# A change to a kernel

A Trainium2 kernel in raw Bass for eight cores. Each change is traced through the code before it is run; then its result is given, and at the end why.

## The inputs

From the reference program:

~~~python
D_MODEL = 2048
BATCH = 2
SEQ = 4096
DEPTH = 1
HEAD_DIM = 128
HEADS_PER_GROUP = 8
DILATED_GROUPS = ((128, 1), (512, 4), (2048, 16))
N_ATTN_GROUPS = len(DILATED_GROUPS)
ATTN_QKV = N_ATTN_GROUPS * HEADS_PER_GROUP * HEAD_DIM
ATTN_OUT = HEADS_PER_GROUP * HEAD_DIM
BLK = 128
ROPE_THETA = 500000.0
ROT_DIM = HEAD_DIM // 4
POOL_SIZES = (2, 4, 8, 16)
POOL_WIDTH = D_MODEL // 2
POOL_GROUP = POOL_WIDTH // len(POOL_SIZES)
IN_COLS = 3 * ATTN_QKV + ATTN_OUT + 2 * POOL_WIDTH + 2 * D_MODEL
NORM_EPS = 1e-6
kernel_name = "hybrid_dilated_attn_pool_gated_merge"
def setup_inputs(seed: int = 0) -> dict:
    key = jax.random.key(seed)
    ks = jax.random.split(key, 12)
    f = jnp.float32
    x = jax.random.normal(ks[0], (BATCH, SEQ, D_MODEL), f)
    norm_gain = 1.0 + 0.02 * jax.random.normal(ks[1], (D_MODEL,), f)
    w_in = jax.random.normal(ks[2], (D_MODEL, IN_COLS), f) * D_MODEL ** -0.5
    b_gates = 0.02 * jax.random.normal(ks[3], (2 * D_MODEL,), f)
    q_norm_gain = 1.0 + 0.02 * jax.random.normal(ks[4], (HEAD_DIM,), f)
    k_norm_gain = 1.0 + 0.02 * jax.random.normal(ks[5], (HEAD_DIM,), f)
    pool_maps = jax.random.normal(ks[6], (len(POOL_SIZES), POOL_GROUP, POOL_GROUP), f) * POOL_GROUP ** -0.5
    pool_scale = 1.0 + 0.1 * jax.random.normal(ks[7], (POOL_WIDTH,), f)
    w_branch_attn = jax.random.normal(ks[8], (ATTN_OUT, D_MODEL), f) * ATTN_OUT ** -0.5
    w_branch_pool = jax.random.normal(ks[9], (POOL_WIDTH, D_MODEL), f) * POOL_WIDTH ** -0.5
    w_out = jax.random.normal(ks[10], (D_MODEL, D_MODEL), f) * D_MODEL ** -0.5
    return {"x": x, "norm_gain": norm_gain, "w_in": w_in, "b_gates": b_gates,
            "q_norm_gain": q_norm_gain, "k_norm_gain": k_norm_gain,
            "pool_maps": pool_maps, "pool_scale": pool_scale,
            "w_branch_attn": w_branch_attn, "w_branch_pool": w_branch_pool, "w_out": w_out}
~~~

## The kernel

This version passes the check below. Parts that the changes do not touch are left out, as marked.

~~~python
import numpy as np
import concourse.bass as bass
import concourse.mybir as mybir
from concourse.bass_utils import run_bass_kernel_spmd
F32 = mybir.dt.float32
BF16 = mybir.dt.bfloat16
AF = mybir.ActivationFunctionType
ALU = mybir.AluOpType
D = 2048
KC = 16
TOWN = 1024
THALO = 2048
NTOK = TOWN + THALO
SEQ = 4096
EPS = 1e-6
NHEAD = 8
SQ128 = float(np.sqrt(128.0))
PRE = 16
CQ, CK, CV, CZA, CU, CZP, CG = 0, 3072, 6144, 9216, 10240, 11264, 12288
C_QG, C_KG, C_PS, C_BG, C_IC = 0, 1, 2, 10, 42
NCST = 42 + 64
M_A, M_B, M_C = 0, 512, 1024
NMSK = 1536
T_G = (0, 1152, 2688)
NTAB = 1152 + 1536 + 3072
class Buf:
    __slots__ = ("name", "w", "r")
    def __init__(self, name):
        self.name = name
        self.w = None
        self.r = {}
class Op:
    __slots__ = ("eng", "fn", "deps", "signal", "semval", "key", "seq", "isdma", "end")
class Sched:
    ENGS = ("pe", "act", "dve", "pool", "sp")
    def __init__(self, nc, sems):
        self.nc = nc
        self.sems = sems
        self.streams = {e: [] for e in self.ENGS}
        self.seqctr = {k: 0 for k in sems}
        self.semcnt = {k: 0 for k in sems}
        self.waited = {e: {k: 0 for k in sems} for e in self.ENGS}
        self.T = {e: 0.0 for e in self.ENGS}
        self.chan = {e: 0.0 for e in self.ENGS}
    def op(self, eng, fn, reads=(), writes=(), dsem=None, cost=0.2, kb=0, behind=()):
        o = Op()
        o.eng = eng
        o.fn = fn
        o.signal = False
        o.semval = None
        o.isdma = dsem is not None
        o.key = dsem if dsem is not None else eng
        o.seq = self.seqctr[o.key]
        self.seqctr[o.key] += 1
        deps = {}
        def add(d):
            if d is None or d is o:
                return
            cur = deps.get(d.key)
            if cur is None or cur.seq < d.seq:
                deps[d.key] = d
        for b in behind:
            add(b.w)
        for b in reads:
            add(b.w)
        for b in writes:
            add(b.w)
            for d in b.r.values():
                add(d)
        for b in reads:
            b.r[o.key] = o
        for b in writes:
            b.w = o
            b.r = {}
        o.deps = deps
        at = self.T[eng]
        for d in deps.values():
            if not (d.eng == "pe" and eng == "pe"):
                at = max(at, d.end + 0.1)
        if o.isdma:
            self.T[eng] = at + 0.1
            self.chan[eng] = max(self.chan[eng], at + 1.5) + kb / (270.0 if kb >= 1024 else 540.0)
            o.end = self.chan[eng] + 0.7
        else:
            self.T[eng] = at + cost
            o.end = at + cost + (0.25 if eng == "pe" else 0.05)
        self.streams[eng].append(o)
        return o
    def ready_at(self, reads, writes):
        at = 0.0
        for b in reads:
            if b.w is not None and b.w.key != "pe":
                at = max(at, b.w.end)
        for b in writes:
            if b.w is not None and b.w.key != "pe":
                at = max(at, b.w.end)
            for d in b.r.values():
                if d.key != "pe":
                    at = max(at, d.end)
        return at
    def emit(self):
# ... lines 102 to 104 left out
        for e in self.ENGS:
            for o in streams[e]:
# ... lines 107 to 111 left out
                for d in o.deps.values():
                    if d.eng == "pe" and o.eng == "pe" and not d.isdma:
                        continue
                    d.signal = True
# ... lines 116 to 125 left out
        def run(ename, eng):
            w = waited[ename]
            for o in streams[ename]:
                for k, d in o.deps.items():
                    if d.eng == "pe" and ename == "pe" and not d.isdma:
                        continue
                    if w[k] < d.semval:
# ... lines 133 to 141 left out
        with nc.Block() as block:
            @block.tensor
            def _(t):
                run("pe", t)
            @block.scalar
            def _(a):
                run("act", a)
            @block.vector
            def _(v):
                run("dve", v)
            @block.gpsimd
            def _(g):
                run("pool", g)
            @block.sync
            def _(s):
                run("sp", s)
class Ring:
    def __init__(self, tiles, name):
        self.t = tiles
        self.n = len(tiles)
        self.B = [Buf(f"{name}{i}") for i in range(self.n)]
        self.ctr = 0
        self.owner = [None] * self.n
    def next_free(self):
        return self.owner[self.ctr % self.n] is None
    def next_owner(self):
        return self.owner[self.ctr % self.n]
    def take(self, owner):
        i = self.ctr % self.n
        self.ctr += 1
        self.owner[i] = owner
        return i
    def free(self, i):
        self.owner[i] = None
class Cond:
    __slots__ = ("reads", "writes", "rings", "after", "heavy")
    def __init__(self, reads=(), writes=(), rings=(), after=(), heavy=0.0):
        self.heavy = heavy
        self.reads = reads
        self.writes = writes
        self.rings = rings
        self.after = after
class Task:
    def __init__(self, gen_fn):
        self.done = False
        self.cond = None
        self.gen = gen_fn(self)
class Tasks:
    MARGIN = 0.6
    def __init__(self, S):
        self.S = S
        self.live = []
    def spawn(self, gen_fn):
        t = Task(gen_fn)
        self.live.append(t)
        self.step(t)
        return t
    def step(self, t):
        try:
            t.cond = next(t.gen)
        except StopIteration:
            t.done = True
            self.live.remove(t)
    def when(self, t):
        c = t.cond
        at = self.S.ready_at(c.reads, c.writes) + self.MARGIN
        for r in c.rings:
            i = r.ctr % r.n
            at = max(at, self.S.ready_at((), (r.B[i],)) + self.MARGIN)
        return at
    def can(self, t):
        c = t.cond
        return all(a.done for a in c.after) and all(r.next_free() for r in c.rings)
    def ready(self, t):
        return self.can(t) and self.when(t) <= self.S.T["pe"]
    def force(self, t):
        c = t.cond
        for a in c.after:
            self.finish(a)
        for r in c.rings:
            while not r.next_free():
                self.force(r.next_owner())
        self.step(t)
    def finish(self, t):
        while not t.done:
            self.force(t)
    def acquire(self, ring):
        while not ring.next_free():
            self.force(ring.next_owner())
    def pump(self, n=2):
        T = self.S.T
        for _ in range(n):
            for t in self.live:
                if not t.cond.heavy and self.ready(t):
                    self.step(t)
                    break
            else:
                late = max(T["dve"], T["act"]) - T["pe"]
                for t in self.live:
                    if t.cond.heavy and late <= t.cond.heavy and self.ready(t):
                        self.step(t)
                        break
                else:
                    return
    def drain(self, which=None):
        def left():
            return [t for t in self.live if which is None or t in which]
        while left():
            ls = [t for t in left() if self.can(t)]
            if ls:
                t = min(ls, key=lambda x: self.when(x))
                self.step(t)
            else:
                self.force(left()[0])
def build_program(debug=False):
    nc = bass.Bass("TRN2", target_bir_lowering=False)
    xh = nc.dram_tensor("xh", [NTOK, D], F32, kind="ExternalInput").ap()
    w_in = nc.dram_tensor("w_in", [128 * 128, KC * 128], F32, kind="ExternalInput").ap()
    w_y = nc.dram_tensor("w_y", [16 * 128, 16 * 128], F32, kind="ExternalInput").ap()
    w_out = nc.dram_tensor("w_out", [4 * 128, KC * 512], F32, kind="ExternalInput").ap()
    pmaps = nc.dram_tensor("pmaps", [128, 8 * 256], F32, kind="ExternalInput").ap()
    gain = nc.dram_tensor("gain", [128, D], F32, kind="ExternalInput").ap()
    cst_d = nc.dram_tensor("cst", [128, NCST], F32, kind="ExternalInput").ap()
    idn_d = nc.dram_tensor("idn", [128, 128], F32, kind="ExternalInput").ap()
    msk_d = nc.dram_tensor("msk", [128, NMSK], F32, kind="ExternalInput").ap()
    tab_d = nc.dram_tensor("tab", [64, NTAB], F32, kind="ExternalInput").ap()
    out_d = nc.dram_tensor("out", [TOWN, D], F32, kind="ExternalOutput").ap()
    pt_d = nc.dram_tensor("pt_spill", [128, 8 * TOWN], BF16, kind="Internal").ap()
    from contextlib import ExitStack
    es = ExitStack()
    with es:
        base = ((int(nc.sbuf_base) + 63) // 64) * 64
        limit = int(nc.sbuf_top)
        pos = [base]
        def place(name, shape, dt, at=None):
            n = 1
            for s in shape[1:]:
                n *= s
            nbytes = n * (4 if dt == F32 else 2)
            if at is None:
                at = pos[0]
                pos[0] += ((nbytes + 31) // 32) * 32
                assert pos[0] <= limit, (name, pos[0], limit)
            assert at + nbytes <= limit, (name, at, nbytes, limit)
            return nc.alloc_sbuf_tensor_at("s_" + name, shape, dt, offset=at)
        class Zone:
            def __init__(self, at, size):
                self.at, self.end = at, at + size
            def put(self, name, shape, dt):
                n = 1
                for s in shape[1:]:
                    n *= s
                nbytes = n * (4 if dt == F32 else 2)
                t = place(name, shape, dt, at=self.at)
                self.at += ((nbytes + 31) // 32) * 32
                assert self.at <= self.end, (name, self.at, self.end)
                return t
        hTo = place("hTo", [128, KC, PRE + TOWN], BF16)
        hTo_at = pos[0] - KC * (PRE + TOWN) * 2
        hTh_at = pos[0]
        hTh = place("hTh", [128, KC, THALO], BF16)
        aT_at = pos[0]
        aT = place("aT", [128, NHEAD, TOWN], BF16)
        zs_t = [place(f"zs{i}", [128, TOWN], F32, at=aT_at + 4 * TOWN * 2 + i * TOWN * 4) for i in range(2)]
        NW = 4
        wr = place("wr", [128, NW, KC, 128], BF16)
        mskb = place("mskb", [128, NMSK], BF16)
        ident = place("ident", [128, 128], BF16)
        tab_at = pos[0]
        tab = place("tab", [64, NTAB], BF16)
        cst = place("cst", [128, NCST], F32)
        ones = place("ones", [128, 128], BF16)
        halfb = place("halfb", [128, 32], F32)
        stat = place("stat", [128, 3 * 24], F32)
        dfix = place("dfix", [128, 16], F32)
        sq_t = [place(f"sq{i}", [128, 512], BF16) for i in range(2)]
        rr_t = [place(f"rr{i}", [128, 512], F32) for i in range(2)]
        R_at = pos[0]
        R_size = limit - R_at
        zA = Zone(R_at, R_size)
        xt_t = [zA.put(f"xt{i}", [128, D], F32) for i in range(3)]
        xn_t = [zA.put(f"xn{i}", [128, D], BF16) for i in range(2)]
        gb = zA.put("gb", [128, D], F32)
        UW = PRE + TOWN
        uext0 = [zA.put(f"ua{i}", [128, UW], F32) for i in range(2)]
        zM = Zone(tab_at, NTAB * 2)
        pm = zM.put("pm", [128, 8, 256], BF16)
        uext1 = [zA.put("ub0", [128, UW], F32), zM.put("ub1", [128, UW], F32)]
        ptr_t = [zA.put(f"pt{i}", [128, TOWN], BF16) for i in range(2)]
        zB = Zone(R_at, R_size)
        vS2 = zB.put("vSc", [128, 24, 256], BF16)
        vS1 = zB.put("vSb", [128, 12, 256], BF16)
        kS = [None, None]
        qS = [None, None]
        rot_t = [None, None]
        kS[1] = zB.put("kS1", [128, 3072], BF16)
        qS[1] = zB.put("qS1", [128, 1024], BF16)
        rot_t[1] = zB.put("rot1", [64, 1024], BF16)
        E_t = [zB.put(f"E{i}", [128, 512], BF16) for i in range(3)]
        kS[0] = zB.put("kS0", [128, 3072], BF16)
        qS[0] = zB.put("qS0", [128, 1024], BF16)
        ND_t = [zB.put(f"ND{i}", [128, 2, TOWN], F32) for i in range(2)]
        rot_t[0] = zB.put("rot0", [64, 1024], BF16)
        vS_t = [vS1, vS2]
        zC = Zone(R_at, R_size)
        mT = zC.put("mT", [128, KC, TOWN], BF16)
        wo = [None] * 4
        wo[0] = zC.put("wo0", [128, KC, 512], BF16)
        zH = Zone(hTh_at, KC * THALO * 2)
        pT = zH.put("pT", [128, 8, TOWN], BF16)
        tg_at = zH.at
        tga_t = [zH.put(f"tga{i}", [128, TOWN], F32) for i in range(3)]
        tgp_t = [zH.put(f"tgp{i}", [128, TOWN], F32) for i in range(3)]
        wo[1] = zH.put("wo1", [128, KC, 512], BF16)
        zT = Zone(tg_at, 6 * TOWN * 4)
        xr_t = [zT.put(f"xr{i}", [128, 512], F32) for i in range(4)]
        ob_t = [zT.put(f"ob{i}", [128, 512], F32) for i in range(4)]
        wo[2] = place("wo2", [128, KC, 512], BF16, at=hTh_at)
        wo[3] = place("wo3", [128, KC, 512], BF16, at=hTo_at)
        def psb(name):
            return es.enter_context(nc.psum_tensor("p_" + name, [128, 512], F32))
        pp_t = [psb(f"pp{i}") for i in range(3)]
        pS = psb("pS")
        psc_t = [psb(f"psc{i}") for i in range(2)]
        pnd_t = [psb(f"pnd{i}") for i in range(2)]
        semnames = (["pe", "act", "dve", "pool", "sp"] + [f"dw{i}" for i in range(NW)]
                    + [f"dx{i}" for i in range(4)] + [f"dc{i}" for i in range(8)] + [f"dp{i}" for i in range(3)]
                    + [f"drot{i}" for i in range(4)] + [f"dwo{i}" for i in range(4)]
                    + [f"dr{i}" for i in range(4)] + [f"do{i}" for i in range(4)])
        sems = {k: es.enter_context(nc.semaphore("s_" + k)) for k in semnames}
        S = Sched(nc, sems)
        TK = Tasks(S)
        B_hO = [Buf(f"hO{i}") for i in range(9)]
        B_hH = [Buf(f"hH{i}") for i in range(16)]
        B_aT = [Buf(f"aT{h}") for h in range(NHEAD)]
        B_wr = [Buf(f"wr{i}") for i in range(NW)]
        B_msk, B_id, B_tab, B_cst, B_ones, B_halfb = (Buf("msk"), Buf("id"), Buf("tab"), Buf("cst"), Buf("ones"),
                                                      Buf("halfb"))
        pp = Ring(pp_t, "pp")
        psc = Ring(psc_t, "psc")
        pnd = Ring(pnd_t, "pnd")
        B_pS = Buf("pS")
        sq = Ring(sq_t, "sq")
        rr = Ring(rr_t, "rr")
        def inherit(new, olds):
            for o in olds:
                for d in [o.w] + list(o.r.values()):
                    if d is None:
                        continue
                    cur = new.r.get(d.key)
                    if cur is None or cur.seq < d.seq:
                        new.r[d.key] = d
        def mm(out, lhsT, rhs, start, stop, n, reads, writes):
            S.op("pe", lambda t: t.matmul(out, lhsT=lhsT, rhs=rhs, start=start, stop=stop),
                 reads=reads, writes=writes, cost=n / 2400.0 + 0.0025)
        def act(out, in_, func, n, reads, writes, **kw):
            S.op("act", lambda a: a.activation(out=out, in_=in_, func=func, **kw), reads=reads, writes=writes,
                 cost=0.18 + n * 0.00085)
        def acopy(out, in_, n, reads, writes):
            S.op("act", lambda a: a.copy(out=out, in_=in_), reads=reads, writes=writes, cost=0.17 + n * 0.00083)
        def tt(out, in0, in1, op, n, reads, writes, cost=None):
            S.op("dve", lambda v: v.tensor_tensor(out=out, in0=in0, in1=in1, op=op), reads=reads, writes=writes,
                 cost=cost if cost is not None else 0.16 + n * 0.00105)
        def stt(out, in0, scalar, in1, op0, op1, n, reads, writes, cost=None):
            S.op("dve", lambda v: v.scalar_tensor_tensor(out=out, in0=in0, scalar=scalar, in1=in1, op0=op0, op1=op1),
                 reads=reads, writes=writes, cost=cost if cost is not None else 0.16 + n * 0.00105)
        wctr = [0]
        def load_w(src, row0, behind=()):
            i = wctr[0] % NW
            wctr[0] += 1
            S.op("pool", lambda g: g.dma_start(out=wr[:, i], in_=src[row0:row0 + 128, :].rearrange(
                "p (k c) -> p k c", k=KC)), behind=behind, writes=[B_wr[i]], dsem=f"dw{i}", kb=1024)
            return i
        def load_wblock(col0, behind=()):
            return load_w(w_in, col0, behind)
        S.op("pool", lambda g: g.dma_start(out=ident[:], in_=idn_d), writes=[B_id], dsem="dc0", kb=64)
        B_gb = Buf("gb")
        S.op("act", lambda a: a.dma_start(out=cst[:], in_=cst_d), writes=[B_cst], dsem="dc2", kb=53)
        S.op("dve", lambda v: v.memset(ones[:], 1.0), writes=[B_ones])
        B_stat0 = Buf("stat")
        S.op("dve", lambda v: v.memset(stat[:], 0.0), writes=[B_stat0])
        tiles = [("o", i) for i in range(9)] + [("h", i) for i in (14, 13, 12)] + [("h", i) for i in range(12)]
        xt = Ring(xt_t, "xt")
        xn = Ring(xn_t, "xn")
        B_st = [Buf(f"st{j}") for j in range(24)]
        loaded = {}
        def issue_x(j):
            wh, ti = tiles[j]
            i = xt.take("x")
            loaded[j] = i
            if wh == "o" and ti == 8:
                inherit(B_x8, [xt.B[i]])
                S.op("sp", lambda s: s.dma_start(out=xt_t[i][0:16, :], in_=xh[NTOK - 16:NTOK, :]),
                     writes=[xt.B[i]], dsem=f"dx{i}", kb=128)
                S.op("sp", lambda s: s.dma_start(out=xt_t[i][16:128, :], in_=xh[THALO - 128:THALO - 16, :]),
                     writes=[B_x8], dsem="dx3", kb=896)
                return
            row = ti * 128 if wh == "h" else THALO - PRE + ti * 128
            S.op("sp", lambda s: s.dma_start(out=xt_t[i][:], in_=xh[row:row + 128, :]),
                 writes=[xt.B[i]], dsem=f"dx{i}", kb=1024)
        B_x8 = Buf("x8")
        issue_x(0)
        S.op("sp", lambda s: s.dma_start(out=gb[:], in_=gain), writes=[B_gb], dsem="dc1", kb=1024)
        issue_x(1)
        issue_x(2)
        w01 = [load_wblock(CU, [B_gb]), load_wblock(CU + 128, [xt.B[loaded[1]]])]
        XLATE = 4.0
        tile_task = {}
        tp_t = [p[:, :].bitcast(BF16) for p in pnd_t]
        def x_task(j):
            wh, ti = tiles[j]
            own = wh == "o"
            x8 = [B_x8] if own and ti == 8 else []
            def gen(me):
                yield Cond(after=[tile_front[j - 1]] if j else [])
                xi = loaded[j]
                c0 = 3 * j
                yield Cond(reads=[xt.B[xi]] + x8, rings=[xn], heavy=0.0 if own else XLATE)
                ni = xn.take(me)
                S.op("act", lambda a: a.activation(out=xn_t[ni][:], in_=xt_t[xi][:], func=AF.Square,
                                                   accum_out=stat[:, c0:c0 + 1]),
                     reads=[xt.B[xi], B_stat0] + x8, writes=[xn.B[ni], B_st[j]], cost=2.1)
                act(stat[:, c0 + 1:c0 + 2], stat[:, c0:c0 + 1], AF.Ln, 1, [B_st[j]], [B_st[j]], bias=float(D * EPS))
                act(stat[:, c0 + 2:c0 + 3], stat[:, c0 + 1:c0 + 2], AF.Exp, 1, [B_st[j]], [B_st[j]], scale=-0.5,
                    bias=float(0.5 * np.log(D)))
                stt(xn_t[ni][:], xt_t[xi][:], stat[:, c0 + 2:c0 + 3], gb[:], ALU.mult, ALU.mult, 2048,
                    [xt.B[xi], B_st[j], B_gb] + x8, [xn.B[ni]], cost=2.35)
                xt.free(xi)
                tile_front[j].done = True
                if j + 3 < 24:
                    if x8:
                        inherit(xt.B[xi], x8)
                    issue_x(j + 3)
                for half in range(2):
                    yield Cond(reads=[xn.B[ni], B_id], rings=[pnd], heavy=0.0 if own else XLATE)
                    pi = pnd.take(me)
                    for k8 in range(8):
                        kc = half * 8 + k8
                        S.op("pe", lambda t, kc=kc, k8=k8, pi=pi: t.transpose(
                            tp_t[pi][:, k8 * 128:(k8 + 1) * 128], xn_t[ni][:, kc * 128:(kc + 1) * 128], ident[:]),
                            reads=[xn.B[ni], B_id], writes=[pnd.B[pi]], cost=0.056)
                    ks = slice(half * 8, half * 8 + 8)
                    i_ap = tp_t[pi].rearrange("p (k c) -> p k c", c=128)
                    if not own:
                        parts = [(hTh[:, ks, ti * 128:ti * 128 + 128], i_ap, 1024, B_hH[ti])]
                    elif ti < 8:
                        parts = [(hTo[:, ks, ti * 128:ti * 128 + 128], i_ap, 1024, B_hO[ti])]
                    else:
                        parts = [(hTo[:, ks, TOWN:TOWN + PRE], i_ap[:, :, 0:16], 128, B_hO[8]),
                                 (hTh[:, ks, THALO - 128:THALO - 16], i_ap[:, :, 16:128], 896, B_hH[15])]
                    on_act = half == 0 and (not own or ti % 2 == 1)
                    for (o_ap, p_ap, n, bd) in parts:
                        if on_act:
                            acopy(o_ap, p_ap, n, [pnd.B[pi]], [bd])
                        else:
                            S.op("dve", lambda v, o_ap=o_ap, p_ap=p_ap: v.tensor_copy(out=o_ap, in_=p_ap),
                                 reads=[pnd.B[pi]], writes=[bd], cost=0.1 + n * 0.00058)
                    pnd.free(pi)
                xn.free(ni)
                if own and ti == 0:
                    acopy(hTh[:, :, THALO - PRE:THALO], hTo[:, :, 0:PRE], 256, [B_hO[0]], [B_hH[15]])
            return gen
        class Flag:
            def __init__(self):
                self.done = False
        tile_front = [Flag() for _ in range(24)]
        order_of = {t: j for j, t in enumerate(tiles)}
        xorder = []
        def need_tiles(keys):
            for j in sorted(order_of[k] for k in keys):
                while not tile_task[j].done:
                    ok = [t for t in xorder[:j + 1] if not t.done and TK.can(t)]
                    if ok:
                        TK.step(min(ok, key=lambda t: TK.when(t)))
                    else:
                        live = [t for t in xorder if not t.done]
                        TK.acquire(live[0].cond.rings[0])
        for j in range(24):
            t = TK.spawn(x_task(j))
            tile_task[j] = t
            xorder.append(t)
        B_pm = Buf("pm")
        def own_reads(lo, hi):
            return [B_hO[i] for i in range(lo // 128, (hi + 127) // 128)]
        def own_tiles(lo, hi):
            return [("o", i) for i in range(lo // 128, (hi + 127) // 128)]
        def project(wi, mov, n, hreads, me="main"):
            TK.acquire(pp)
            i = pp.take(me)
            for kc in range(KC):
                mm(pp_t[i][:, 0:n], wr[:, wi, kc, :], mov(kc), kc == 0, kc == KC - 1, n,
                   [B_wr[wi]] + hreads, [pp.B[i]])
                if kc % 4 == 3:
                    TK.pump()
            return i
        def proj_own(wi, lo, n):
            need_tiles(own_tiles(lo, lo + n))
            return project(wi, lambda kc: hTo[:, kc, lo:lo + n], n, own_reads(lo, lo + n))
        B_ua = [Buf("ua0"), Buf("ua1")]
        B_ub = [Buf("ub0"), Buf("ub1")]
        B_dfix = Buf("dfix")
        ptr = Ring(ptr_t, "pt")
        B_ptd = Buf("ptd")
        dT, B_dT = aT, B_aT
        msk_loaded = [False]
        def u_group(blk, wi, lo, n):
            i = proj_own(wi, lo, n)
            acopy(uext0[blk % 2][:, lo:lo + n], pp_t[i][:, 0:n], n, [pp.B[i]], [B_ua[blk % 2]])
            pp.free(i)
        def u_block(blk):
            wi = load_wblock(CU + blk * 128)
            for (lo, n) in ((0, 347), (347, 347), (694, 346)):
                u_group(blk, wi, lo, n)
            u_pool(blk)
        def u_pool(blk):
            gq = blk // 2
            ksz = 2 ** (gq + 1)
            ub = blk % 2
            u0, Bu0 = uext0[ub], B_ua[ub]
            cur, Bc = u0, Bu0
            sh = 1
            for step in range(gq + 1):
                nx, Bn = uext1[step % 2], B_ub[step % 2]
                lo = 2 * sh - 1
                tt(nx[:, lo:UW], cur[:, lo:UW], cur[:, lo - sh:UW - sh], ALU.add, UW - lo, [Bc], [Bn])
                cur, Bc = nx, Bn
                sh *= 2
            stt(dT[:, blk, :], cur[:, PRE:UW], 1.0 / ksz, u0[:, PRE:UW], ALU.mult, ALU.subtract, 1024,
                [Bc, Bu0], [B_dT[blk]])
            tt(dfix[:], cur[:, PRE:PRE + 16], cst[:, C_IC + 16 * gq:C_IC + 16 * gq + 16], ALU.mult, 16,
               [Bc, B_cst], [B_dfix])
            tt(dT[:, blk, 0:16], dfix[:], u0[:, PRE:PRE + 16], ALU.subtract, 16, [B_dfix, Bu0], [B_dT[blk]])
        def silu(i, ri):
            act(rr_t[ri][:], pp_t[i][:], AF.Exp, 512, [pp.B[i]], [rr.B[ri]], scale=-1.0)
            act(rr_t[ri][:], rr_t[ri][:], AF.Ln, 512, [rr.B[ri]], [rr.B[ri]], bias=1.0)
            act(rr_t[ri][:], rr_t[ri][:], AF.Exp, 512, [rr.B[ri]], [rr.B[ri]], scale=-1.0)
        def pool_map(eb2, m, pi_, s_ap, Bs):
            gq, half = eb2 // 2, eb2 % 2
            si = psc.take("map")
            for k2 in range(2):
                mm(psc_t[si][:], pm[:, 2 * gq + k2, 128 * half:128 * half + 128],
                   dT[:, 2 * gq + k2, 512 * m:512 * m + 512], k2 == 0, k2 == 1, 512,
                   [B_pm, B_dT[2 * gq + k2]], [psc.B[si]])
            stt(ptr_t[pi_][:, 512 * m:512 * m + 512], psc_t[si][:], cst[:, C_PS + eb2:C_PS + eb2 + 1],
                s_ap, ALU.mult, ALU.mult, 512, [psc.B[si], Bs, B_cst], [ptr.B[pi_]])
            psc.free(si)
            if m == 1:
                S.op("sp", lambda s: s.dma_start(out=pt_d[:, eb2 * TOWN:(eb2 + 1) * TOWN], in_=ptr_t[pi_][:]),
                     reads=[ptr.B[pi_]], writes=[B_ptd], dsem="dp0", kb=256)
                ptr.free(pi_)
        B_zs = [Buf("zs0"), Buf("zs1")]
        def z_early(eb2, wi, m):
            i = proj_own(wi, PRE + 512 * m, 512)
            TK.acquire(rr)
            ri = rr.take("main")
            silu(i, ri)
            tt(zs_t[eb2][:, 512 * m:512 * m + 512], pp_t[i][:], rr_t[ri][:], ALU.mult, 512, [pp.B[i], rr.B[ri]],
               [B_zs[eb2]])
            rr.free(ri)
            pp.free(i)
        def map_early(eb2):
            TK.acquire(ptr)
            pi_ = ptr.take("main")
            def gen(me):
                for m in range(2):
                    yield Cond(reads=[B_pm, B_dT[0], B_dT[1], B_zs[eb2]], rings=[psc])
                    pool_map(eb2, m, pi_, zs_t[eb2][:, 512 * m:512 * m + 512], B_zs[eb2])
            t = TK.spawn(gen)
            ptr.owner[pi_] = None if t.done else t
            early.append(t)
        early = []
        def zp_block(eb2):
            gq = eb2 // 2
            wi = load_wblock(CZP + eb2 * 128)
            pi_ = None
            for m in range(2):
                i = proj_own(wi, PRE + 512 * m, 512)
                if m == 0:
                    TK.acquire(ptr)
                    pi_ = ptr.take("main")
                def gen(me, i=i, m=m, pi_=pi_):
                    yield Cond(rings=[rr])
                    ri = rr.take(me)
                    silu(i, ri)
                    tt(rr_t[ri][:], pp_t[i][:], rr_t[ri][:], ALU.mult, 512, [pp.B[i], rr.B[ri]], [rr.B[ri]])
                    pp.free(i)
                    yield Cond(reads=[B_pm, B_dT[2 * gq], B_dT[2 * gq + 1]], rings=[psc])
                    pool_map(eb2, m, pi_, rr_t[ri][:], rr.B[ri])
                    rr.free(ri)
                t = TK.spawn(gen)
                pp.owner[i] = None if t.done else t
                ptr.owner[pi_] = None if t.done else t
        for j in range(9):
            need_tiles([("o", j)])
            if j == 3 or j == 4:
                w01.append(load_wblock(CZP + (j - 3) * 128, [xt.B[loaded[j]]]))
            if j:
                for blk in range(2):
                    u_group(blk, w01[blk], 128 * j - 128, 144 if j == 8 else 128)
            if j == 5 or j == 6:
                z_early(j - 5, w01[2 + j - 5], 0)
        S.op("pool", lambda g: g.dma_start(out=pm[:], in_=pmaps.rearrange("p (g e) -> p g e", g=8)),
             writes=[B_pm], dsem="dc3", kb=1024)
        u_pool(0)
        u_pool(1)
        for eb2 in range(2):
            z_early(eb2, w01[2 + eb2], 1)
            map_early(eb2)
        for gq in range(1, 4):
            if gq == 2:
                TK.finish(early[0])
                TK.finish(early[1])
                for i in range(4):
                    inherit(B_dT[4 + i], [B_zs[i // 2]])
            u_block(2 * gq)
            if gq == 1:
                S.op("pool", lambda g: g.dma_start(out=mskb[:], in_=msk_d), writes=[B_msk], dsem="dc4", kb=768)
            u_block(2 * gq + 1)
            zp_block(2 * gq)
            zp_block(2 * gq + 1)
        TK.drain()
        SEQ_G = ((1, 2, 0), (2, 1, 0), (1, 2, 0), (2, 1, 0))
        pre_v = (load_wblock(CV + SEQ_G[0][0] * 1024), load_wblock(CV + SEQ_G[0][0] * 1024 + 128))
        inherit(B_tab, [B_pm] + B_ub)
        S.op("pool", lambda g: g.dma_start(out=tab[:], in_=tab_d), writes=[B_tab], dsem="dc5", kb=768)
        B_kS = [Buf("kS0"), Buf("kS1")]
        B_qS = [Buf("qS0"), Buf("qS1")]
# ... lines 669 to 671 left out
        E = Ring(E_t, "E")
        B_ND = [Buf("ND0"), Buf("ND1")]
        p1 = xt.B + xn.B + [B_gb] + B_ua + B_ub + ptr.B
        for b in B_kS + B_qS + B_vS + rot.B + B_rot2 + E.B + B_ND:
            inherit(b, p1)
        def viewd(ap2, r):
            return ap2 if r == 1 else ap2.rearrange("p (l r) -> p r l", r=r)
        def halo_reads(lo, hi):
            return [B_hH[i] for i in range(lo // 128, (hi + 127) // 128)]
        def qk_groups(g, kind, u):
            ks, qs = kS[u], qS[u]
# ... lines 683 to 730 left out
        def rope_task(st, BD, ch, stts):
            c0, c1, t0 = ch
            n = c1 - c0
            def gen(me):
# ... lines 735 to 737 left out
                Ba, Bb = rot.B[ri], B_rot2[ri]
                S.op("sp", lambda s: s.dma_start(out=rt_[32:48, 0:n], in_=st[16:32, c0:c1]),
                     reads=[BD], writes=[Ba], dsem=f"drot{2 * ri}", kb=32)
                S.op("sp", lambda s: s.dma_start(out=rt_[48:64, 0:n], in_=st[0:16, c0:c1]),
                     reads=[BD], writes=[Bb], dsem=f"drot{2 * ri + 1}", kb=32)
                yield Cond(reads=[Ba, Bb], heavy=1.5)
                def tv(row):
                    if t0 is None:
                        return tab1[row:row + 32, :, 128:384]
                    return tab[row:row + 32, t0:t0 + n]
                def shp(a_):
                    return a_.rearrange("p (r l) -> p r l", r=4) if t0 is None else a_
# ... lines 750 to 753 left out
                tt(dv, dv, shp(rt_[0:32, 0:n]), ALU.add, n, [BD, Ba], [BD], cost=cst_)
                rot.free(ri)
            return TK.spawn(gen)
        def proj_qk(kind, g, h, u):
            st = kS[u] if kind == "k" else qS[u]
            BD = B_kS[u] if kind == "k" else B_qS[u]
# ... lines 760 to 762 left out
            for (wh, lo, n, r, dst) in qk_groups(g, kind, u):
                if wh == "h":
                    i = project(wi, lambda kc: hTh[:, kc, lo:lo + n], n, halo_reads(lo, lo + n))
                else:
                    i = proj_own(wi, PRE + lo, n)
                def gen(me, i=i, n=n, r=r, dst=dst):
# ... lines 769 to 773 left out
                    mm(pS[:, 0:n], ones[:], sq_t[si][:, 0:n], True, True, n, [sq.B[si], B_ones], [B_pS])
                    sq.free(si)
                    act(rr_t[ri][:, 0:n], pS[:, 0:n], AF.Ln, n, [B_pS], [rr.B[ri]], bias=float(128 * EPS))
                    act(rr_t[ri][:, 0:n], rr_t[ri][:, 0:n], AF.Exp, n, [rr.B[ri]], [rr.B[ri]], scale=-0.5)
                    stt(dst, viewd(pp_t[i][:, 0:n], r), cst[:, gcol:gcol + 1], viewd(rr_t[ri][:, 0:n], r),
                        ALU.mult, ALU.mult, n, [pp.B[i], rr.B[ri], B_cst], [BD], cost=0.2 + n * 0.0016)
                    rr.free(ri)
                    pp.free(i)
                t = TK.spawn(gen)
                pp.owner[i] = None if t.done else t
                stts.append(t)
            return [rope_task(st, BD, ch, stts) for ch in rope_chunks(g, kind)]
        def v_tiles(g):
            res = []
            if g == 0:
                res.append((lambda kc: hTh[:, kc, 1920:2048], [B_hH[15]]))
                for t in range(8):
                    res.append((lambda kc, t=t: hTo[:, kc, PRE + 128 * t:PRE + 128 * t + 128], B_hO[t:t + 2]))
            elif g == 1:
                for r in range(4):
                    res.append((lambda kc, r=r: hTh[:, kc, 1536 + r:2048:4], B_hH[12:16]))
                    for t in range(2):
                        res.append((lambda kc, r=r, t=t: hTo[:, kc, PRE + 512 * t + r:PRE + 512 * t + 512:4],
                                    B_hO[4 * t:4 * t + 5]))
            else:
                for r in range(16):
                    res.append((lambda kc, r=r: hTh[:, kc, r:2048:16], B_hH))
                for r in range(8):
                    res.append((lambda kc, r=r: hTo[:, kc, PRE + r:PRE + 1024:8], B_hO))
            return res
        def proj_v(g, hp, vi):
# ... lines 805 to 811 left out
            for t0 in range(0, len(tl), 2):
# ... lines 813 to 815 left out
                for c, (lhs, hr) in enumerate(grp):
                    for kc in range(KC):
                        mm(pp_t[i][:, 256 * c:256 * c + 256], lhs(kc), wr[:, w0:w0 + 2, kc, :], kc == 0,
                           kc == KC - 1, 256, [B_wr[w0], B_wr[w1]] + list(hr), [pp.B[i]])
                        if kc % 8 == 7:
                            TK.pump()
                n = 256 * len(grp)
                acopy(vS_t[vi][:, t0:t0 + len(grp), :], pp_t[i][:, 0:n].rearrange("p (t c) -> p t c", c=256), n,
                      [pp.B[i]], [B_vS[vi]])
                pp.free(i)
        MA = mskb[:, M_A:M_A + 512]
        MB = mskb[:, M_B:M_B + 512]
        MC = mskb[:, M_C:M_C + 512]
# ... lines 829 to 879 left out
        def attention(g, h, u, vi, first, last, ropes):
            batches, numview, pview = attn_batches(g, h, u, vi)
            Bk, Bq, Bv = B_kS[u], B_qS[u], B_vS[vi]
            NDs, BN = ND_t[h % 2], B_ND[h % 2]
            prev = [last_attn[0]] if last_attn[0] is not None else []
            def gen(me):
                est = {}
                def s_cond():
                    return Cond(reads=[Bk, Bq], rings=[psc, E], heavy=1.5)
                def s_stage(bi):
                    sc, mask, pv = batches[bi]
                    si = psc.take(me)
                    for (kap, qap, e0, nq) in sc:
                        mm(psc_t[si][:, e0:e0 + nq], kap, qap, True, True, nq, [Bk, Bq], [psc.B[si]])
                    ei = E.take(me)
                    est[bi] = ei
                    act(E_t[ei][:], psc_t[si][:], AF.Exp, 512, [psc.B[si]], [E.B[ei]], scale=SQ128)
                    psc.free(si)
                    tt(E_t[ei][:], E_t[ei][:], mask, ALU.mult, 512, [E.B[ei], B_msk], [E.B[ei]], cost=0.42)
                def p_cond(bi):
                    return Cond(reads=[E.B[est[bi]], Bv], rings=[pnd], heavy=1.5)
                def p_stage(bi):
# ... lines 902 to 904 left out
                    P = pnd_t[pi_]
# ... lines 906 to 919 left out
                    else:
                        tt(numview(bi), pview(P[:]), numview(bi), ALU.add, 512, [pnd.B[pi_], BN], [BN], cost=0.75)
                    pnd.free(pi_)
                    E.free(ei)
                yield Cond(after=prev + ropes)
                seq = [("s", 0), ("s", 1), ("s", 2), ("p", 0), ("s", 3), ("p", 1), ("p", 2), ("p", 3)]
# ... lines 926 to 940 left out
        def proj_z(h):
            wi = load_wblock(CZA + h * 128)
            NDs, BN = ND_t[h % 2], B_ND[h % 2]
            for m in range(2):
                i = proj_own(wi, PRE + 512 * m, 512)
                def gen(me, i=i, m=m):
                    ms = slice(512 * m, 512 * m + 512)
                    yield Cond(rings=[rr])
                    ri = rr.take(me)
                    act(rr_t[ri][:], pp_t[i][:], AF.Exp, 512, [pp.B[i]], [rr.B[ri]], scale=-1.0)
                    act(rr_t[ri][:], rr_t[ri][:], AF.Ln, 512, [rr.B[ri]], [rr.B[ri]], bias=1.0)
                    act(rr_t[ri][:], rr_t[ri][:], AF.Exp, 512, [rr.B[ri]], [rr.B[ri]], scale=-1.0)
                    tt(rr_t[ri][:], pp_t[i][:], rr_t[ri][:], ALU.mult, 512, [pp.B[i], rr.B[ri]], [rr.B[ri]])
                    pp.free(i)
                    yield Cond(reads=[BN], after=[attn_of[h]])
                    tt(aT[:, h, ms], NDs[:, 0, ms], rr_t[ri][:], ALU.mult, 512, [BN, rr.B[ri]], [B_aT[h]])
                    rr.free(ri)
                t = TK.spawn(gen)
                pp.owner[i] = None if t.done else t
# ... lines 960 to 983 left out
        tgp = Ring(tgp_t, "tgp")
        B_mT = [Buf(f"mT{i}") for i in range(KC)]
        B_wo = [Buf(f"wo{i}") for i in range(4)]
        xr = Ring(xr_t, "xr")
        ob = Ring(ob_t, "ob")
        for b in [B_pT, B_wo[1]] + tga.B + tgp.B:
            inherit(b, B_hH)
        S.op("sp", lambda s: s.dma_start(out=pT[:], in_=pt_d.rearrange("p (e t) -> p e t", e=8)),
             reads=[B_ptd], writes=[B_pT], dsem="dp1", kb=2048)
        S.op("dve", lambda v: v.tensor_scalar_mul(out=halfb[:], in0=cst[:, C_BG:C_BG + 32], scalar1=0.5),
             reads=[B_cst], writes=[B_halfb])
        tg_of = {}
        def gates(db):
            ai, pi_ = tga.take("main"), tgp.take("main")
            tg_of[db] = (ai, pi_)
            for which, ring, ti in ((0, tga, ai), (1, tgp, pi_)):
                wi = load_wblock(CG + which * D + db * 128)
                bcol = which * KC + db
                for m in range(2):
                    i = proj_own(wi, PRE + 512 * m, 512)
                    act(ring.t[ti][:, 512 * m:512 * m + 512], pp_t[i][:], AF.Tanh, 512, [pp.B[i], B_halfb],
                        [ring.B[ti]], bias=halfb[:, bcol:bcol + 1], scale=0.5)
                    pp.free(i)
        def load_wo(cg, piece):
            S.op("pool", lambda g: g.dma_start(
                out=wo[cg][:, 4 * piece:4 * piece + 4, :],
                in_=w_out[cg * 128:(cg + 1) * 128, piece * 2048:(piece + 1) * 2048].rearrange(
                    "p (k c) -> p k c", k=4)), writes=[B_wo[cg]], dsem=f"dwo{cg}", kb=1024)
        def merge(db):
            wi = load_w(w_y, db * 128)
            ai, pi_ = tg_of[db]
            for m in range(2):
                ms = slice(512 * m, 512 * m + 512)
                for k0, src, Bs, ring, tg, ti in ((0, aT, B_aT, psc, tga, ai), (8, pT, [B_pT] * 8, pnd, tgp, pi_)):
                    bi = ring.take("main")
                    for h in range(8):
                        mm(ring.t[bi][:], wr[:, wi, k0 + h, :], src[:, h, ms], h == 0, h == 7, 512,
                           [B_wr[wi], Bs[h]], [ring.B[bi]])
                    stt(tg.t[ti][:, ms], tg.t[ti][:, ms], 1.0, ring.t[bi][:], ALU.add, ALU.mult, 512,
                        [tg.B[ti], ring.B[bi]], [tg.B[ti]])
                    ring.free(bi)
            tt(mT[:, db, :], tga_t[ai][:], tgp_t[pi_][:], ALU.add, 1024, [tga.B[ai], tgp.B[pi_]], [B_mT[db]])
            tga.free(ai)
            tgp.free(pi_)
        gates(0)
        proj_z(6)
# ... lines 1030 to 1035 left out
        pieces = [(0, p) for p in range(4)] + [(1, p) for p in range(4)]
        for db in range(KC):
            merge(db)
            if db + 2 < KC:
                gates(db + 2)
            if db >= 2 and pieces:
# ... lines 1042 to 1051 left out
        for cg in range(4):
            cs = slice(512 * cg, 512 * cg + 512)
            for tt_ in range(8):
                ts_ = slice(128 * tt_, 128 * tt_ + 128)
                xi = xr.take("main")
                xr.free(xi)
                S.op("act", lambda a, xi=xi, tt_=tt_, cs=cs: a.dma_start(
                    out=xr_t[xi][:], in_=xh[THALO + 128 * tt_:THALO + 128 * tt_ + 128, cs]),
                    writes=[xr.B[xi]], dsem=f"dr{xi}", kb=256)
                P, BP = banks[n_out % 4]
                n_out += 1
                for db in range(KC):
                    mm(P[:], mT[:, db, ts_], wo[cg][:, db, :], db == 0, db == KC - 1, 512, [B_mT[db], B_wo[cg]], [BP])
                oi = ob.take("main")
                ob.free(oi)
                stt(ob_t[oi][:], P[:], 0.5, xr_t[xi][:], ALU.mult, ALU.add, 512, [BP, xr.B[xi]], [ob.B[oi]])
                S.op("sp", lambda s, oi=oi, ts_=ts_, cs=cs: s.dma_start(out=out_d[ts_, cs], in_=ob_t[oi][:]),
                     reads=[ob.B[oi]], dsem=f"do{oi}", kb=256)
        S.emit()
    return nc
# ... lines 1072 to 1114 left out
_NC_CACHE = {}
def kernel(x, norm_gain, w_in, b_gates, q_norm_gain, k_norm_gain, pool_maps, pool_scale,
# ... lines 1117 to 1126 left out
    idn = np.eye(128, dtype=np.float32)
    if "nc" not in _NC_CACHE:
        _NC_CACHE["nc"] = build_program()
    nc = _NC_CACHE["nc"]
# ... lines 1131 to 1154 left out
~~~

## The check

Each version is built for the chip and then run in the instruction-level simulator with its race detector on. The run must end, and the outputs must be finite and agree with the reference within bounds. A version can fail by a data race, a semaphore race, a deadlock, NaN or inf, wrong values, a read of memory that it has not written, or a refusal by the build. The simulator fills memory that was never written with NaN and refuses most reads of bytes that still belong to an earlier tile. The race detector takes semaphore waits and drains, with what follows from them, as order. Queue order serves between TensorE's matmuls and transposes, except in the row-tile case below; on another engine it does not order a compute instruction's write after an earlier compute instruction's read, whatever the distance. It also counts as data races, when nothing orders them, two engines on one PSUM bank and 32-partition quadrant, reads included; two matmuls from different row tiles of one tiling mode into one bank and quadrant; and two Pool instructions in which different Q7 cores both read or both write the same 16 partitions, the cores being counted from each operand's start partition. A wait on an engine's compute instruction covers its earlier compute instructions. Most reads of SBUF or PSUM bytes last written under another tensor's name are refused, padding included.

## Change 1, to the kernel above

~~~diff
--- before.py
+++ after.py
@@ -365,7 +365,7 @@
         psc_t = [psb(f"psc{i}") for i in range(2)]
         pnd_t = [psb(f"pnd{i}") for i in range(2)]
         semnames = (["pe", "act", "dve", "pool", "sp"] + [f"dw{i}" for i in range(NW)]
-                    + [f"dx{i}" for i in range(4)] + [f"dc{i}" for i in range(8)] + [f"dp{i}" for i in range(3)]
+                    + [f"dx{i}" for i in range(4)] + ["dt0", "dt1"] + [f"dc{i}" for i in range(8)] + [f"dp{i}" for i in range(3)]
                     + [f"drot{i}" for i in range(4)] + [f"dwo{i}" for i in range(4)]
                     + [f"dr{i}" for i in range(4)] + [f"do{i}" for i in range(4)])
         sems = {k: es.enter_context(nc.semaphore("s_" + k)) for k in semnames}
@@ -472,6 +472,13 @@
                     if x8:
                         inherit(xt.B[xi], x8)
                     issue_x(j + 3)
+                if not own:
+                    for kc in range(KC):
+                        S.op("sp", lambda s, kc=kc: s.dma_start_transpose(
+                            out=hTh[:, kc, ti * 128:ti * 128 + 128], in_=xn_t[ni][:, kc * 128:kc * 128 + 128]),
+                            reads=[xn.B[ni]], writes=[B_hH[ti]], dsem=f"dt{ni}", kb=32)
+                    xn.free(ni)
+                    return
                 for half in range(2):
                     yield Cond(reads=[xn.B[ni], B_id], rings=[pnd], heavy=0.0 if own else XLATE)
                     pi = pnd.take(me)
~~~

### Trace

1. Hunk 1 adds semaphores `dt0` and `dt1` to `semnames`. Hunk 2 makes a halo tile in `x_task`, after `issue_x(j + 3)`, queue 16 SP transposes from `xn_t[ni]` to `hTh[:, kc, ti*128:+128]` on `dt{ni}`, free xn and return. Halo tiles thereby skip the PE transposes, the pnd ring and the ACT/DVE copies.

2. Names. `Sched` builds `seqctr`, `semcnt` and `waited` from `sems`, so the new keys exist. The count goes from 5+4+4+8+3+4+4+4+4 = 40 to 42, against 256 in hardware. `ni` is 0 or 1, since `xn_t` has two tiles.

3. Is the operand legal? Both sides are 2-byte BF16, the destination is SBUF, the queue is SP, and each side is 128 × 128. The Trainium skill's DMA page requires a 2-byte dtype, an SBUF destination and an HWDGE queue such as SP, plus a partition count that is a multiple of 16 and 32-byte alignment. Column offsets in hTh are kc*4096 + ti*256 bytes, and in xn kc*256 bytes. All are aligned.

4. Is the value right? xn is [token, feature]; the transpose of column block kc gives [feature, token], which is what `hTh[:, kc, ...]` held before through the PE. The lambda binds kc by default; ti belongs to the task and ni to one generator, so neither changes before `emit`.

5. First halo tile, j = 9, ti = 14. The transpose of kc 0 reads `xn.B[ni]`, whose `w` is the DVE `stt`; SP therefore waits for normalized data, not the Square scratch. kc 1 writes `B_hH[14]`, whose `w` is kc 0, so it waits for that full completion. This repeats to kc 15. Hence the last transpose, stored as `B_hH[14].w`, stands for all sixteen.

6. Could shared increments satisfy a wait too early? Inside a tile only one transpose is in flight per semaphore, by step 5. Assuming 16 per DMA (the increment line in `emit` is left out), the tile adds 256. When a later tile reuses ni, its Square writes `xn.B[ni]` and takes the `dt{ni}` reader left by the last transpose as a dependency. DVE `stt` follows ACT through `xn.B`, and SP follows DVE. The new increments start only after the old 256 are complete and waited for.

7. Is freeing xn while its transposes are pending a WAR hazard? `xn.free(ni)` is only build-time ownership. `xn.B[ni].r[f"dt{ni}"]` still holds the last transpose, which the next ACT writer must wait for; covered by `for d in b.r.values(): add(d)`.

8. Two crossbar transposes in flight on different descriptor streams would corrupt each other, as the skill's DMA page warns. Tiles on dt0 and dt1 may overlap, but all are issued from SP, one stream. Printed ACT and Pool DMAs are plain loads or casts. No remote writes appear.

9. Destinations: the halo list is 14, 13, 12, then 0 to 11. Tile 15 is filled by the own tile 8 and the ti = 0 copy in columns 1920 to 2047. The last halo trip, ti = 11, covers 1408 to 1535. No overlap.

10. Readers: halo projections pass `B_hH` in `hreads`, and `TK.drain()` precedes the attention phase, so each transpose has been traced first. PE then waits for dt0 or dt1. Reuse of zone R inherits `xn.B` through `p1`, with its dt readers; pT, tga, tgp and wo1 inherit `B_hH`. Both reuse paths keep the order.

11. Can SP block for ever? `issue_x(j + 3)` is queued before tile j's transposes and waits only for earlier ACT/DVE uses. Transposes wait for the earlier `stt`. Every dependency points to an op created earlier, so streams cannot form a cycle. On the scheduler side, `return` raises StopIteration and `step` marks the task done; the front flag was set before. A blocked `live[0]` can only be at a yield that has rings, since its predecessor's front is done.

12. Removed waits: halo tiles no longer take pnd, so its PE and copy dependencies vanish together; own tiles still use that path unchanged.

13. The riskiest access is the reuse of xn under pending transposes; it is closed by the `dt{ni}` reader entry and the `B_hH[ti]` write chain. No fault was found; the remaining doubt is builder acceptance of the SBUF-to-SBUF transpose call. The forecast is a pass.

Verdict before the run: it passes the check (chance of passing: 80 in 100).

### Result

The version passed the check.

## Why change 1 passed

A near version failed with a semaphore race:

~~~text
SemaphoreRace: Activation (I-11305) waits for semaphore $113 s_dt >= 768, which can be met by SP (I-16150) (incremented it to 528), SP (I-16152) (incremented it to 544), SP (I-16154) (incremented it to 560), SP (I-16156) (incremented it to 576), SP (I-16158) (incremented it to 592), SP (I-16160) (incremented it to 608), SP (I-16162) (incremented it to 624), SP (I-16164) (incremented it to 640), SP (I-16166) (incremented it to 656), SP (I-16168) (incremented it to 672), SP (I-16170) (incremented it to 688), SP (I-16172) (incremented it to 704), SP (I-16174) (incremented it to 720), SP (I-16176) (incremented it to 736), SP (I-16178) (incremented it to 752), SP (I-16180) (incremented it to 768) [cut]
~~~

From that version to this one:

~~~diff
--- before.py
+++ after.py
@@ -366,5 +366,5 @@
         pnd_t = [psb(f"pnd{i}") for i in range(2)]
         semnames = (["pe", "act", "dve", "pool", "sp"] + [f"dw{i}" for i in range(NW)]
-                    + [f"dx{i}" for i in range(4)] + ["dt"] + [f"dc{i}" for i in range(8)] + [f"dp{i}" for i in range(3)]
+                    + [f"dx{i}" for i in range(4)] + ["dt0", "dt1"] + [f"dc{i}" for i in range(8)] + [f"dp{i}" for i in range(3)]
                     + [f"drot{i}" for i in range(4)] + [f"dwo{i}" for i in range(4)]
                     + [f"dr{i}" for i in range(4)] + [f"do{i}" for i in range(4)])
@@ -477,5 +477,5 @@
                         S.op("sp", lambda s, kc=kc: s.dma_start_transpose(
                             out=hTh[:, kc, ti * 128:ti * 128 + 128], in_=xn_t[ni][:, kc * 128:kc * 128 + 128]),
-                            reads=[xn.B[ni]], writes=[B_hH[ti]], dsem="dt", kb=32)
+                            reads=[xn.B[ni]], writes=[B_hH[ti]], dsem=f"dt{ni}", kb=32)
                     xn.free(ni)
                     return
~~~

The easiest place to break is two halo tiles in flight at once. Inside a tile, each transpose writes the same `B_hH[ti]`, so it waits for the one before it. Consecutive tiles write different `B_hH` entries and use different `xn` slots, so nothing makes one tile's first transpose wait for the previous tile's last.

`dsem=f"dt{ni}"` keeps the counts apart. A slot is reused only after its next Square, which writes `xn.B[ni]`, has waited for that slot's last transpose. The `stt` follows that Square, and the new transposes follow the `stt`. So no new increment of a `dt{ni}` can come before the wait on its old total, and the highest count on a key covers every earlier tile of that slot.

The near version put all tiles on `"dt"`. Each tile adds 16 × 16 = 256, so 768 is the third halo tile's total, and the listed values 528 to 768 are that tile's sixteen steps. The ACT wait is likely the Square reusing its slot, with the fourth tile's transposes able to supply counts meanwhile; the cut message does not name the pair. The error's name and its "can be met by" point to one wait that different sets of increments could satisfy. The Trainium skill's DMA page agrees: one semaphore per in-flight slot, not per stream.

On a chip. No chip run of this version is shown, and a pass in the simulator leaves that open.

The trace in hindsight. The forecast was right. Step 6 decided it: it followed the reuse of a slot through Square, `stt` and SP to show that new `dt{ni}` increments start after the old total is waited for, which is what the near version lacked.

Step 11 is false where it says `issue_x(j + 3)` "waits only for earlier ACT/DVE uses": `add(b.w)` also makes it wait for that slot's previous load, on `dx{i}`. The no-cycle argument stands, since that load is earlier too.

Step 6 assumed 16 per DMA, the line in `emit` being left out; the near version's message shows steps of 16. The pass settles step 13's doubt about the builder accepting the SBUF-to-SBUF transpose.

To carry over. When DMAs are issued from rotating buffer slots, check that a semaphore's next increments are ordered after the wait on its previous total, or after the increments that this wait counted; a chain inside one tile does not order the next tile's DMAs, so give each slot its own semaphore.
